# A change to a kernel

A Trainium2 kernel in raw Bass. Each change is traced through the code before it is run; then its result is given, and at the end why.

## The inputs

From the reference program:

~~~python
D_MODEL = 2048
BATCH = 1
SEQ = 256
DEPTH = 2
EPS = 1e-6
POOL_WINDOWS = (2, 4, 8, 16)
POOL_GROUPS = len(POOL_WINDOWS)
POOL_WIDTH = D_MODEL // 2
POOL_GC = POOL_WIDTH // POOL_GROUPS
DSA_HEADS = 16
DSA_HEAD_DIM = 64
DSA_WIDTH = DSA_HEADS * DSA_HEAD_DIM
IDX_HEADS = 16
IDX_DIM = 64
DSA_MAX_TOPK = 256
Q_BLOCK = 128
SWA_Q_HEADS = 32
SWA_KV_HEADS = 4
SWA_HEAD_DIM = 64
SWA_WIDTH = SWA_Q_HEADS * SWA_HEAD_DIM
WINDOW = 128
NUM_BUCKETS = 32
MAX_DISTANCE = 1024
BIAS_HEADS = 32
EVEN_SPLITS = (POOL_WIDTH, POOL_WIDTH,
               DSA_WIDTH, DSA_HEAD_DIM, DSA_HEAD_DIM,
               DSA_WIDTH,
               IDX_HEADS * IDX_DIM, IDX_DIM, IDX_HEADS)
EVEN_IN = sum(EVEN_SPLITS)
EVEN_OUT_IN = POOL_WIDTH + DSA_WIDTH
ODD_SPLITS = (SWA_WIDTH, SWA_KV_HEADS * SWA_HEAD_DIM, SWA_KV_HEADS * SWA_HEAD_DIM, SWA_WIDTH)
ODD_IN = sum(ODD_SPLITS)
DEPTH_2 = 1
N_HEADS = 8
HEAD_DIM = 128
ATTN_W = N_HEADS * HEAD_DIM
MOBA_BLOCK = 256
MOBA_TOPK = 3
LRU_CONV = 4
def setup_inputs(seed=0):
    out = dict(first_inputs(seed))
    for name, value in second_inputs(seed + 1).items():
        if name != "x":
            out[name + "_2"] = value
    return out
def setup_inputs(seed=0):
    import zlib
    import numpy as np
    out = dict(_drawn_inputs(seed))
    spreads = {}
    factors = {'even_norm': 2.721,
     'even_pool_scale': 5.976,
     'even_q_gain': 8.0,
     'even_k_gain': 8.0,
     'odd_norm': 8.0,
     'odd_q_gain': 8.0,
     'odd_k_gain': 8.0,
     'odd_sinks': 8.775,
     'norm_mix_g_2': 12.13,
     'gate_b_2': 30.915,
     'rel_table_2': 200.0,
     'lru_ba_2': 200.0,
     'lru_bx_2': 200.0,
     'norm_mlp_g_2': 110.139,
     'final_g_2': 21.78,
     'lru_conv_b_2': 64.0,
     'lru_lambda_2': 26.472,
     'w_attn_o_2': 7.786,
     'lru_conv_w_2': 8.0,
     'lru_wa_2': 8.0,
     'lru_wx_2': 8.0,
     'w_lru_o_2': 8.0}
    for name, (base, spread) in spreads.items():
        noise = np.random.default_rng([zlib.crc32(name.encode()), seed]).standard_normal(out[name].shape)
        drawn = base * np.exp(spread * noise) if base else spread * noise
        out[name] = jnp.asarray(drawn.astype(out[name].dtype))
    for name, factor in factors.items():
        out[name] = (out[name] * factor).astype(out[name].dtype)
    return out
~~~

## The kernel

This version passes the check below. Parts that the changes do not touch are left out, as marked.

~~~python
import math
from contextlib import ExitStack, contextmanager
import numpy as np
import concourse.bass as bass
from concourse import mybir
F32 = mybir.dt.float32
F32R = mybir.dt.float32r
ALU = mybir.AluOpType
ACT = mybir.ActivationFunctionType
AX_X = mybir.AxisListType.X
P = 128
T = 256
D = 2048
NT = D // P
HALF = NT // 2
# ... lines 16 to 18 left out
SUB = 1024
# ... lines 20 to 22 left out
HD = 64
# ... lines 24 to 27 left out
ROWS = 384
# ... lines 29 to 40 left out
L2_SUMS = (10, 20, 34, 52)
L2_VAR = (11, 21, 35, 52)
L2_ROOT = (11, 21, 35, 53)
# ... lines 44 to 49 stand in the diff
                  ("pool_scale", HALF), ("dsa_q", 1), ("dsa_k", 1), ("swa_q", 1), ("swa_k", 1),
                  ("gate_b", 3 * NT), ("conv_w", 4 * HALF), ("conv_b", HALF), ("ba", HALF),
                  ("bx", HALF), ("lam", HALF), ("sc_w", 3 * HALF), ("sinks", SWA_HEADS)):
    SMALL[_name] = N_SMALL
    N_SMALL += _n
class Count:
    def __init__(self, sem):
        self.sem, self.base, self.i, self.step = sem, 0, None, 0
    @property
    def value(self):
        return self.base if self.i is None else self.i * self.step + self.base
    def add(self, n=1):
        self.base += n
        return self.value
@contextmanager
def loop(eng, n, steps):
    starts = [c.base for c, _ in steps]
    with eng.Fori(0, n) as i:
        for c, step in steps:
            c.i, c.step = i, step
        yield i
    for (c, step), start in zip(steps, starts):
        assert c.base == start + step, (c.sem, c.base - start, step)
# ... lines 73 to 101 left out
DSA = Attention(DSA_HEADS, HD, 0, [L1_ATTEND + 2 + n for n in (0, 4, 7, 10, 14, 18, 21, 24)])
# ... lines 103 to 106 left out
BEFORE = {}
# ... lines 108 to 112 left out
def build(nc, x_in, w_in, small_in_dram, tables_in, onehot_in, const_in, out):
# ... lines 114 to 123 left out
    with ExitStack() as ctx:
        def sem(name):
            return ctx.enter_context(nc.semaphore(name))
        X = fixed("X", [P, NT, T])
# ... lines 128 to 136 left out
        S = fixed("S", [P, 8 * HALF, T])
        small = fixed("small", [P, N_SMALL])
        ident = fixed("ident", [P, P])
        ones = fixed("ones", [P, P])
        pair = fixed("pair", [P, 2])
        rs = fixed("rs", [P, T])
# ... lines 143 to 156 left out
        gg = fixed("gg", [P, 2])
# ... lines 158 to 161 left out
        def col(name, k=0, n=1):
            a = SMALL[name] + k
            return small[:, a:a + n]
# ... lines 165 to 167 left out
        ROWS_SB = view("ROWS_SB", [32, 3, ROWS], unit(7))
# ... lines 169 to 192 left out
        LRU_A = view("LRU_A", [P, HALF, T], gunit(3))
        LRU_A2 = view("LRU_A2", [P, HALF, T], pts_at)
        LRU_M = S[:, 24:32, :]
        XC = S[:, 56:64, :]
        SP8 = view("SP8", [P, 8, HALF], rq_at)
        MIX = S[:, 0:16, :]
        SG = S[:, 16:18, :]
        MT = S[:, 20:22, :]
        YT = S[:, 22:24, :]
        UT = S[:, 0:2, :]
        UU = S[:, 4:6, :]
        LAST_SQ = S[:, 8:12, :]
        LBUF = {a: view(f"L{n}", [P, 2, 4, T], o) for n, (a, o) in
                enumerate(((DSA, unit(7)), (SWA, unit(5)), (MOBA, gunit(2))))}
        BBUF = {a: view(f"B{n}", [P, 2, 4, T], o) for n, (a, o) in
                enumerate(((DSA, unit(6)), (SWA, unit(6)), (MOBA, unit(7))))}
        GP = ctx.enter_context(nc.psum_tensor("GP", [P, 2, 4, T], F32))
        LOG = ctx.enter_context(nc.psum_tensor("LOG", [P, 2, 512], F32))
        PT = ctx.enter_context(nc.psum_tensor("PT", [P, 4, P], F32))
        OP = ctx.enter_context(nc.psum_tensor("OP", [P, 512], F32))
        def gate_sums(gate, n):
            if gate == 0:
                return LOG[:, n // 2, (n % 2) * T:(n % 2 + 1) * T]
            return OP[:, (n % 2) * T:(n % 2 + 1) * T] if n >= 2 else PT[:, 2 * n:2 * n + 2, :].rearrange("p b q -> p (b q)")
        def halves_of(block):
            return GP[:, block % 2].rearrange("p (n h) t -> p n h t", h=2)
        raw_full = [sem(f"raw_full{k}") for k in range(AHEAD)]
        hi_ready, lo_ready, subs_used = sem("hi_ready"), sem("lo_ready"), sem("subs_used")
        psum_free, lo_taken = sem("psum_free"), sem("lo_taken")
        consts_in = sem("consts_in")
        small_in, sq0_ready = sem("small_in"), sem("sq0_ready")
        x_in_sem = [sem(f"x_in{k}") for k in range(4)]
        hh_ready, hl_ready = sem("hh_ready"), sem("hl_ready")
        gh_ready, gl_ready = sem("gh_ready"), sem("gl_ready")
        sq_ready, ssq_done = sem("sq_ready"), sem("ssq_done")
        var_ready, std_ready = sem("var_ready"), sem("std_ready")
        gate_ready = sem("gate_ready")
        dve_step, pool_step, act_step = sem("dve_step"), sem("pool_step"), sem("act_step")
        consts_set = sem("consts_set")
        rows_done, rows_copied, rows_stored = sem("rows_done"), sem("rows_copied"), sem("rows_stored")
        bias_in = [sem("bias_in0"), sem("bias_in1")]
        idx_ready, idx_free, relu_used = sem("idx_ready"), sem("idx_free"), sem("relu_used")
        score_ready, score_causal = sem("score_ready"), sem("score_causal")
        log_ready, log_free = sem("log_ready"), sem("log_free")
# ... lines 237 to 243 stand in the diff
        once = {n: sem(n) for n in (
            "va_transposed", "va_taken", "ksq1", "ksq1_summed", "q1_squared", "q1_summed",
            "dsa_operands", "silu_pool", "pooled", "pooled_hi", "pooled_lo",
            "v2_transposed", "v2_taken", "ksq2", "ksq2_summed",
            "v3_transposed0", "v3_transposed1", "v3_transposed2", "v3_transposed3",
# ... lines 249 to 268 stand in the diff
            pt_free = [None]
            def three(o, wh, wl, r2, start, stop):
                pe.matmul(o, wh, r2[:, 0, :], start=start, stop=False, skip_group_check=True)
                pe.matmul(o, wh, r2[:, 1, :], start=False, stop=False, skip_group_check=True)
                return pe.matmul(o, wl, r2[:, 0, :], start=False, stop=stop, skip_group_check=True)
            def take_high():
                pe.wait_ge(hi_ready, sub.value + 1)
                return sub.base % AHEAD
            def by_halves(o, w, r, start, stop):
                for m in range(2):
                    c = slice(HD * m, HD * m + HD)
                    mm = pe.matmul(o[c], w[:, c], r, start=start, stop=stop, skip_group_check=True)
                return mm
            def take_sub():
                pe.wait_ge(lo_ready, sub.value + 1)
                return sub.base % AHEAD
            def open_block():
                if blk.base >= 2:
                    pe.wait_ge(psum_free, blk.value - 1)
                blk.add()
                return blk.base - 1
            def gemm(R2, nkt=NT, k0=0, ready=None, tiles=None, tick=None):
# ... lines 291 to 338 left out
            def ssq(n):
                pe.wait_ge(sq_ready, n + 1)
                pe.matmul(OP[:, 0:T], ones[:, :], SQACC[:, 0, :], start=True, stop=False)
                pe.matmul(OP[:, 0:T], ones[:, :], SQACC[:, 1, :], start=False, stop=True)\
                  .then_inc(ssq_done, 1)
# ... lines 344 to 351 left out
            def attend(a, tick, q_of, k_of, v_of):
                u0, bank0, pk0, f0 = BEFORE[a]
                L = LBUF[a]
                for u, d, flush in reversed(a.due(tick)):
                    chunk, qt, _ = a.units[u]
                    nk, packs = P * (qt + 1), a.packs(u)
                    bank, pk, fl = bank0 + a.n_banks(u), pk0 + a.n_packs(u), f0 + a.n_flushes(u)
                    if d == 0:
# ... lines 360 to 362 left out
                        for m, b in turns if a.hd == HD else sorted(turns, key=lambda t: t[1]):
                            h = a.banks(u)[b][m]
                            mm = pe.matmul(LOG[:, (bank + b) % 2, m * nk:(m + 1) * nk],
# ... lines 366 to 373 left out
                    if d - 6 in range(len(packs)):
# ... lines 375 to 378 left out
                        for b, (h, kt) in enumerate(packs[k]):
                            c = (4 * (chunk % a.per) + h) * a.hd
                            mm = by_halves(OP[:, c:c + a.hd], pts[:, (pk + k) % 2, b * P:(b + 1) * P],
                                           v_of(4 * chunk + h, kt), start=(c == 0 and kt == 0), stop=(kt == qt))
                        mm.then_inc(pv_done, 1)
                    if flush == 2:
                        transposes([o_sb[:, b * P:(b + 1) * P] for b in range(4)],
                                   (o_ready, fl + 1), ot_ready, (ot_taken, fl + 1))
# ... lines 387 to 398 stand in the diff
                if n == 0:
                    pe.wait_ge(psum_free, 5)
                if n >= 2:
# ... lines 402 to 404 left out
                for m, h0 in enumerate(even):
                    for b in range(2):
                        h, r = h0 + b, slice(HD * b, HD * b + HD)
                        mm = pe.matmul(LOG[:, b, m * nk:(m + 1) * nk],
                                       S[r, h // 2, qt * P:(qt + 1) * P], IKT[r, 0:nk],
                                       start=True, stop=True, skip_group_check=True)
# ... lines 411 to 422 stand in the diff
                      .then_inc(once["ksq1_summed"], 1)
                if n - L1_INDEX - 1 in range(0, 12, 2):
                    index(n - L1_INDEX - 1)
                if n == L1_QUERIES + 2:
                    pe.wait_ge(once["q1_squared"], 1)
                    pe.wait_ge(idx_free, 12)
                    for qt in range(2):
                        for t in range(HALF):
                            c = DSA_HEADS * qt + 2 * t
                            mm = by_halves(LOG[:, 1, c:c + 2], SQ1[:, t, qt * P:(qt + 1) * P], pair[:, :],
# ... lines 433 to 441 left out
            for half in range(2):
# ... lines 443 to 447 left out
                for g in range(2):
                    for k in range(2):
                        for n in range(2):
                            c = slice(n * P, (n + 1) * P)
# ... lines 452 to 507 left out
            def lru_gates(half):
# ... lines 509 to 515 left out
                for gate in range(2):
                    for n in range(4):
                        c = slice((4 * gate + n) * P, (4 * gate + n + 1) * P)
# ... lines 519 to 526 left out
            for B2, k0, ready in ((G2, 0, (gl_ready, 18)), (G2, HALF, (gl_ready, 19)),
                                  (SC2, 0, (once["sc_lo1"], 1))):
                pe.wait_ge(*ready)
                with loop(pe, 4, [(sub, 3 * AHEAD), (blk, 4)]):
                    for _ in range(2):
# ... lines 532 to 538 left out
            ssq(3)
# ... lines 540 to 542 left out
            for g in range(4):
                if g:
                    gemms(2, H2)
                gemm(G2, ready=(gl_ready, 27 + 8 * g, 2))
                for b in range(3):
                    gemm(G2)
# ... lines 549 to 556 stand in the diff
        @block.scalar
        def _(act):
            sub, blk = Count(hi_ready), Count(psum_free)
            raw = [Count(raw_full[k]) for k in range(AHEAD)]
            gr, var, mix, used = Count(gate_ready), Count(var_ready), Count(mix_ready), Count(subs_used)
            rounds = [(sub, 16), (blk, 4), (used, 16)] + [(c, 16 * 4) for c in raw]
            def splits(n, tick=None):
                for j in range(n):
                    slot = sub.base % AHEAD
                    act.wait_ge(raw_full[slot], raw[slot].add(16))
                    if sub.i is not None or sub.base >= AHEAD:
                        act.wait_ge(subs_used, sub.value - (AHEAD - 1))
                    act.activation(WH[:, slot], RAW[:, slot], ACT.Copy).then_inc(hi_ready, 1)
                    sub.add()
                    if tick:
# ... lines 572 to 577 stand in the diff
                blk.add()
                act.activation(LO[:, :, :], halves_of(blk.base - 1)[:, :, 1, :], ACT.Copy).then_inc(lo_taken, 1)
            def wide_splits(n, tick=None):
                splits(n, tick)
                used.add(n)
                blk.add()
# ... lines 584 to 588 left out
            def h_hi(gain, t0, n, ready):
                act.wait_ge(*ready)
                for k in range(n):
                    act.activation(HH[:, bass.ds(t0 + k, 1), :], X[:, bass.ds(t0 + k, 1), :], ACT.Copy,
                                   scale=small[:, bass.ds(t0 + (SMALL[gain] + k), 1)]).then_inc(hh_ready, 1)
            def paired_residual_blocks(gain, tick):
                wide_splits(14, tick)
                first = (psum_free, blk.value)
                splits(1)
                h_hi(gain, 0, 4, first)
                splits(1)
                used.add(2)
                blk.add()
                second = (psum_free, blk.value)
                splits(2)
                h_hi(gain, 4, 4, second)
                splits(2)
                used.add(4)
                blk.add()
                h_hi(gain, 8, 2, (psum_free, blk.value))
                for t0 in (10, 12, 14):
                    wide_splits(4)
                    h_hi(gain, t0, 2, (psum_free, blk.value))
            def residual_blocks(gain):
                with loop(act, 2, rounds) as i:
                    for b in range(4):
                        wide_splits(4)
                        h_hi(gain, 8 * i + 2 * b, 2, (psum_free, blk.value))
            def attend(a, tick):
                u0, _, pk0, f0 = BEFORE[a]
                L = LBUF[a]
                due = [(u, d, flush, a.units[u][0], a.units[u][1], f0 + a.n_flushes(u))
                       for u, d, flush in a.due(tick)]
                for u, d, flush, chunk, qt, fl in due:
                    if d - 5 in range(len(a.packs(u))):
# ... lines 624 to 627 left out
                        act.activation(pts[:, k % 2, :].rearrange("p (b q) -> p b q", b=4), PT[:, :, :],
                                       ACT.Copy).then_inc(pt_taken, 1)
                    if flush == 2:
# ... lines 631 to 633 left out
                        act.activation(TF[:, :].rearrange("p (b q) -> p b q", b=4), PT[:, :, :],
                                       ACT.Copy).then_inc(ot_taken, 1)
                for u, d, flush, chunk, qt, fl in due:
                    if d == 3:
# ... lines 638 to 642 left out
                        for h in range(4):
                            ins = act.activation(L[:, u % 2, h, 0:nk], L[:, u % 2, h, 0:nk], ACT.Exp,
                                                 bias=neg_max[:, u % 4, h:h + 1],
                                                 accum_out=sums[:, fl % 2, c + h:c + h + 1])
                        ins.then_inc(p_ready, 1)
                for u, d, flush, chunk, qt, fl in due:
                    if flush == a.high_at(u):
                        t0 = 4 * (a.n_flushes(u) // 2) + (HALF if a is DSA else 0)
# ... lines 651 to 677 stand in the diff
                    act.wait_ge(idx_ready, k + 1)
                    if k >= 2:
                        act.wait_ge(relu_used, k - 1)
                    act.activation(RELU[:, k % 2, :], LOG[:, k % 2, :], ACT.Relu).then_inc(idx_free, 1)
                if n == L1_QUERIES:
                    act.wait_ge(psum_free, 9)
                    act.activation(SQ1[:, :, :], S[:, HALF:2 * HALF, :], ACT.Square).then_inc(once["q1_squared"], 1)
# ... lines 685 to 692 left out
                if n == L1_POOL - 5:
                    act.wait_ge(once["pooled"], 1)
                    act.activation(GH[:, 0:8, :], S[:, 0:8, :], ACT.Copy).then_inc(once["pooled_hi"], 1)
# ... lines 696 to 700 left out
            for b in range(20):
                block_splits(lambda j: tick1(4 * b + j))
            for half in range(2):
                wide_splits(1, lambda j: tick1(L1_POOL + half))
                act.wait_ge(psum_free, blk.value)
                act.activation(GH[:, 4 * half:4 * half + 4, :], S[:, 24 + 4 * half:28 + 4 * half, :], ACT.Copy)\
                   .then_inc(gh_ready, 1)
            paired_residual_blocks("g_odd", lambda j: tick1(L1_POOL + 2 + j))
            block_splits()
            token_root()
            block_splits()
            def tick2(n):
                if n == 2:
                    act.wait_ge(psum_free, L1_BLOCKS + 1)
                    act.activation(KSQ2[:, :, :], KV2[:, 0:2, :], ACT.Square).then_inc(once["ksq2"], 1)
                if n == 5:
                    root(TF[:, :].rearrange("p (a t) -> p a t", a=2), o_sb[:, :].rearrange("p (a t) -> p a t", a=2))
                if n + 1 in L2_SUMS:
# ... lines 719 to 722 left out
                    act.activation(SQ2[:, :, :], S[:, 4 * j:4 * j + 4, :], ACT.Square).then_inc(q2_squared, 1)
# ... lines 724 to 734 left out
            block_splits()
            token_root()
            for b in range(3):
                block_splits()
            with loop(act, 2, rounds):
                for _ in range(4):
                    block_splits()
            def lru_sigmoids(gate, half):
                dst, b = ((LRU_M, "ba"), (LRU_I, "bx"))[gate]
                for n in range(4):
                    t = 4 * half + n
                    ins = act.activation(dst[:, t, :], gate_sums(gate, n), ACT.Sigmoid, bias=col(b, t))
                return ins
            def sc_hi(half):
                act.wait_ge(once[f"sc_ready{half}"], 1)
                t = slice(4 * half, 4 * half + 4)
                act.activation(SCH[:, t, :], S[:, 16 + 4 * half:20 + 4 * half, :], ACT.Copy)\
                   .then_inc(once[f"sc_hi{half}"], 1)
            def tick3(n):
                attend(MOBA, n)
                if n == L3_CONV + 16:
                    act.wait_ge(once["xc_ready"], 1)
                    act.activation(XCH[:, :, :], XC, ACT.Copy).then_inc(once["xc_hi"], 1)
# ... lines 758 to 764 left out
                    lru_sigmoids(1, 0).then_inc(once["lru_taken"], 1)
                if n == L3_GATES + 8:
                    act.wait_ge(subs_used, lru_subs[1])
# ... lines 768 to 774 stand in the diff
                        ins = act.activation(LRU_A[:, t, :], LRU_M[:, t, :], ACT.Exp, scale=SP8[:, 6, t:t + 1])
                    if n == L3_LRU:
                        ins.then_inc(once["decays"], 1)
# ... lines 778 to 781 left out
                if n == L3_LRU + 2:
                    act.activation(LRU_A2[:, :, :], LRU_A[:, :, :], ACT.Square).then_inc(once["a_squared"], 1)
# ... lines 784 to 790 left out
                if n == L3_LRU + 17:
                    act.wait_ge(once["lru_ready"], 1)
                    act.activation(GH[:, 8:16, :], S[:, 32:40, :], ACT.Copy).then_inc(gh_ready, 1)
# ... lines 794 to 796 left out
            for b in range(20):
                block_splits(lambda j: tick3(4 * b + j))
                if 4 * b + 4 in (L3_GATES, L3_GATES + 8):
                    splits(1)
# ... lines 801 to 803 left out
            for branch in range(3):
                last = branch == 2
                steps = [(sub, 12), (blk, 4), (used, 12)] + [(c, 16 * 3) for c in raw] + [(mix, 2)] * last
                with loop(act, 4, steps) as i:
                    for b in range(2):
                        block_splits()
                        act.wait_ge(psum_free, blk.value)
                        for k in range(2):
                            t = 4 * i + (2 * b + k + SMALL["gate_b"] + NT * branch)
                            ins = act.activation(SG[:, k, :], MT[:, k, :], ACT.Sigmoid,
                                                 bias=small[:, bass.ds(t, 1)])
                        ins.then_inc(gate_ready, 1)
                        block_splits(subs=2)
                        if last:
                            t = bass.ds(4 * i + 2 * b, 2)
                            act.wait_ge(mix_ready, mix.add())
                            act.activation(GH[:, t, :], MIX[:, t, :], ACT.Copy).then_inc(gh_ready, 1)
            residual_blocks("g_mlp")
            def hidden_hi(t0):
                act.wait_ge(psum_free, blk.value)
                act.activation(GH[:, bass.ds(t0, 2), :], UT, ACT.Square)
                act.activation(UU, UT, ACT.Square).then_inc(gh_ready, 1)
            for g in range(4):
                if g == 0:
                    block_splits()
                    token_root()
                    hidden_hi(0)
                    for b in range(1, 8):
                        block_splits()
                        hidden_hi(2 * b)
                else:
                    with loop(act, 2, rounds) as i:
                        for b in range(4):
                            block_splits()
                            hidden_hi(8 * i + 2 * b)
                if g < 3:
                    with loop(act, 2, rounds):
# ... lines 841 to 849 stand in the diff
            sub, used, blk = Count(lo_ready), Count(subs_used), Count(psum_free)
            hh, gh, gr, steps_n = Count(hh_ready), Count(gh_ready), Count(gate_ready), Count(dve_step)
            std, lo = Count(std_ready), Count(lo_taken)
            adds = [(sub, 16), (used, 16), (blk, 4), (steps_n, 4)]
            rounds = adds + [(lo, 4)]
            def splits(n, tick=None):
                for j in range(n):
                    slot = sub.base % AHEAD
                    dve.wait_ge(hi_ready, sub.value + 1)
                    dve.tensor_tensor(WL[:, slot], RAW[:, slot], WH[:, slot].bitcast(F32), ALU.subtract)\
                       .then_inc(lo_ready, 1)
                    sub.add()
                    if tick:
                        tick(j)
            def step(ins):
                ins.then_inc(dve_step, 1)
                dve.wait_ge(dve_step, steps_n.add())
            def block_done(n):
                dve.wait_ge(subs_used, used.add(n))
                blk.add()
                return GP[:, (blk.base - 1) % 2]
            def whole(dst, n=4):
                used.add(n)
                dve.wait_ge(lo_taken, lo.add())
                blk.add()
                return dve.tensor_tensor(dst, halves_of(blk.base - 1)[:, :, 0, :], LO[:, :, :], ALU.add)
            def rs_of(n):
                return rs[:, None, :].to_broadcast([P, n, T])
            def times_rs(dst):
                step(whole(dst))
                dve.tensor_tensor(dst, dst, rs_of(2), ALU.mult).then_inc(psum_free, 1)
# ... lines 881 to 906 left out
            def add_wide_residual(t0, subs):
                ps = block_done(subs)
                for k in (0, 2):
                    s = slice(t0 + k, t0 + k + 2)
                    ins = dve.tensor_tensor(X[:, s, :], ps[:, k:k + 2], X[:, s, :], ALU.add)
                ins.then_inc(psum_free, 1)
            def add_residual(t0):
# ... lines 914 to 916 left out
                dve.tensor_tensor(X[:, s, :], ps[:, :, 1, :], X[:, s, :], ALU.add).then_inc(psum_free, 1)
# ... lines 918 to 942 left out
            def attend(a, tick, scale, gate=None, mask=None):
                u0, bank0, pk0, f0 = BEFORE[a]
                L, B = LBUF[a], BBUF[a]
# ... lines 946 to 948 left out
                for u, d, flush, chunk, qt, fl in due:
                    if flush == a.high_at(u) + 1:
                        t0 = 4 * (a.n_flushes(u) // 2) + (HALF if a is DSA else 0)
# ... lines 952 to 975 left out
                for u, d, flush, chunk, qt, fl in due:
                    if d == 1:
# ... lines 978 to 983 left out
                        for heads in a.banks(u):
                            dve.wait_ge(log_ready, bank + 1)
                            for m, h in enumerate(heads):
                                ins = dve.scalar_tensor_tensor(
                                    out=L[:, u % 2, h, 0:nk], in0=LOG[:, bank % 2, m * nk:(m + 1) * nk],
                                    scalar=scale(4 * chunk + h, qt), in1=B[:, gc % 2, h, nk - 1::-1],
                                    op0=ALU.mult, op1=ALU.add)
                            ins.then_inc(log_free, 1)
# ... lines 992 to 997 left out
                        ins = dve.tensor_reduce(nm, L[:, u % 2, :, 0:nk], AX_X, ALU.max, negate=True)
                        if a is SWA:
                            step(ins)
                            sink = col("sinks", 4 * chunk, 4)
                            step(dve.scalar_tensor_tensor(out=nm, in0=sink, scalar=-1.0, in1=nm,
                                                          op0=ALU.mult, op1=ALU.min))
                            ins = dve.tensor_tensor(sink_d[:, u % 4, :], sink, nm, ALU.add)
                        ins.then_inc(max_ready, 1)
# ... lines 1006 to 1020 stand in the diff
            for a in range(2):
                ins = dve.tensor_copy(IKT[HD * a:HD * a + HD, :], EB[0:HD, :])
            ins.then_inc(psum_free, 1)
            def scores(n):
# ... lines 1025 to 1028 left out
                for m, h in enumerate(heads):
# ... lines 1030 to 1032 left out
                        step(dve.tensor_scalar(score, relu, w, None, ALU.mult))
                    else:
                        step(dve.scalar_tensor_tensor(out=score, in0=relu, scalar=w, in1=score,
# ... lines 1036 to 1051 stand in the diff
                                                       scalar=gg[0:HD, 0:1], in1=RK1[0:HD, :], op0=ALU.mult,
                                                       op1=ALU.mult)
                    step(ins)
# ... lines 1055 to 1059 left out
                if n == L1_QUERIES + 4:
                    rsqrt(LOG[:, 1, 0:32], HD, TF[:, 0:32], TF[:, T:T + 32], rq[:, 0:32], (once["q1_summed"], 1))
# ... lines 1062 to 1079 left out
            for b in range(20):
                splits(4, lambda j: tick1(4 * b + j))
                t0 = 8 * (0, 1, 3, 2, 4)[b // 4] + 2 * (b % 4)
                times_rs(S[:, t0:t0 + 2, :])
            for half in range(2):
                splits(1, lambda j: tick1(L1_POOL + half))
                ps = block_done(1)
                dve.wait_ge(once["silu_pool"], half + 1)
                for k in range(4):
                    t = 4 * half + k
                    ins = dve.scalar_tensor_tensor(out=S[:, 24 + t, :], in0=ps[:, k], scalar=col("pool_scale", t),
                                                   in1=S[:, 32 + t, :], op0=ALU.mult, op1=ALU.mult)
                ins.then_inc(psum_free, 1)
# ... lines 1093 to 1129 left out
            for b in range(16):
                splits(4, lambda j: tick2(4 * b + j))
                name = L2_ORDER[b // 2]
                t0 = 4 * int(name[1]) + (NT if name[0] == "g" else 0) + 2 * (b % 2)
# ... lines 1134 to 1144 left out
            def taps(dst, src, t, name, n, bias=None):
                w = col(name, HALF * (n - 1) + t)
                if bias is None:
                    ins = dve.tensor_scalar(dst, src, w, None, ALU.mult)
                else:
                    ins = dve.tensor_scalar(dst, src, w, col(bias, t), ALU.mult, ALU.add)
                for d in range(1, n):
                    step(ins)
                    ins = dve.scalar_tensor_tensor(out=dst[:, d:], in0=src[:, 0:T - d],
# ... lines 1154 to 1186 left out
            def tick3(n):
# ... lines 1188 to 1193 left out
                if k in range(0, 16, 2):
                    ins = taps(XC[:, k // 2, :], S[:, 24 + k // 2, :], k // 2, "conv_w", 4, "conv_b")
                    if k == 14:
                        ins.then_inc(once["xc_ready"], 1)
# ... lines 1198 to 1227 left out
                if k == 16:
                    dve.wait_ge(once["gelu_ready"], 1)
                    dve.tensor_tensor(S[:, 32:40, :], S[:, 32:40, :], S[:, 24:32, :], ALU.mult)\
                       .then_inc(once["lru_ready"], 1)
# ... lines 1232 to 1242 left out
            for branch in range(3):
# ... lines 1244 to 1246 left out
                with loop(dve, 4, steps) as i:
                    for b in range(2):
# ... lines 1249 to 1251 left out
                        splits(2)
                        whole(YT, 2).then_inc(psum_free, 1)
                        dve.wait_ge(psum_free, blk.value)
# ... lines 1255 to 1259 left out
                        ins = dve.tensor_tensor(mix, mix, YT, ALU.add)
                        if last:
                            ins.then_inc(mix_ready, 1)
                            g_lo(GL[:, bass.ds(4 * i + 2 * b, 2), :], mix, GH[:, bass.ds(4 * i + 2 * b, 2), :])
            residual_blocks("g_mlp")
            def hidden(t0):
                step(whole(UT))
                dve.scalar_tensor_tensor(out=UT, in0=UT, scalar=0.0, in1=rs_of(2), op0=ALU.max, op1=ALU.mult)\
                   .then_inc(psum_free, 1)
                g_lo(GL[:, bass.ds(t0, 2), :], UU, GH[:, bass.ds(t0, 2), :])
            for g in range(4):
                if g == 0:
                    splits(4)
                    token_norm(3)
                    hidden(0)
                    for b in range(1, 8):
                        splits(4)
                        hidden(2 * b)
                else:
                    with loop(dve, 2, rounds + [(gh, 4)]) as i:
                        for b in range(4):
                            splits(4)
                            hidden(8 * i + 2 * b)
                if g < 3:
                    with loop(dve, 2, adds) as i:
# ... lines 1285 to 1299 stand in the diff
            def step(ins):
                ins.then_inc(pool_step, 1)
                pool.wait_ge(pool_step, steps_n.add())
            def squares(n, ready, groups=4):
                if n:
                    pool.wait_ge(ssq_done, n)
                for j in range(groups):
                    pool.wait_ge(*ready(j))
                    for k in range(4 * j, 4 * j + 4, 2):
                        x = X[:, k:k + 2, :]
# ... lines 1310 to 1315 left out
            def load_biases(a, chunks):
                for chunk in chunks:
# ... lines 1318 to 1323 left out
                    src = bass.AP(bias_rows, (a.row0 + 4 * chunk) * ROWS, [[1, P], [ROWS, 4], [1, T]])
                    pool.dma_start(BBUF[a][:, gc % 2], src).then_inc(bias_in[gc % 2], 16)
            step(pool.memset(ones[:, :], 1.0))
# ... lines 1327 to 1329 left out
            pool.sem_inc(consts_set, 1)
            pool.wait_ge(rows_copied, 1)
            for k, a in enumerate((DSA, SWA, MOBA)):
                pool.dma_start(bias_rows.ap()[a.row0:a.row0 + a.heads, :], ROWS_SB[0:a.heads, k, :])\
# ... lines 1334 to 1394 left out
def weight_stream(a):
# ... lines 1396 to 1399 left out
    subs = [keys.reshape(4, 4, P, 256).transpose(0, 2, 1, 3).reshape(4, P, SUB)]
# ... lines 1401 to 1423 left out
    return np.concatenate(subs, axis=0)
def tiles(v):
    return np.asarray(v, np.float32).reshape(-1, P).T
def kernel(**a):
# ... lines 1428 to 1431 left out
    small = np.concatenate(
# ... lines 1433 to 1448 left out
    ins = [nc.dram_tensor(n, v.shape, F32, kind="ExternalInput").ap() for n, v in arrays.items()]
# ... lines 1450 to 1454 left out
~~~

## The check

Each version is built for the chip and then run in the instruction-level simulator with its race detector on. The run must end, and the outputs must be finite and agree with the reference within bounds. A version can fail by a data race, a semaphore race, a deadlock, NaN or inf, wrong values, a read of memory that it has not written, or a refusal by the build. The simulator fills memory that was never written with NaN and refuses most reads of bytes that still belong to an earlier tile. The race detector takes semaphore waits and drains, with what follows from them, as order. Queue order serves between TensorE's matmuls and transposes, except in the row-tile case below; on another engine it does not order a compute instruction's write after an earlier compute instruction's read, whatever the distance. It also counts as data races, when nothing orders them, two engines on one PSUM bank and 32-partition quadrant, reads included; two matmuls from different row tiles of one tiling mode into one bank and quadrant; and two Pool instructions in which different Q7 cores both read or both write the same 16 partitions, the cores being counted from each operand's start partition. A wait on an engine's compute instruction covers its earlier compute instructions. Most reads of SBUF or PSUM bytes last written under another tensor's name are refused, padding included.

## Change 1, to the kernel above

~~~diff
--- before.py
+++ after.py
@@ -44,6 +44,8 @@
 L2_START = (13, 27, 41, 55)
 L3_CONV, L3_GATES, L3_LRU, L3_SC = 28, 48, 59, 48
 L1_OUT_TILES = (8, 9, 10, 11, 0, 1, 2, 3, 4, 5, 6, 7, 12, 13, 14, 15)
+LAST = ((0, 4), (4, 4), (8, 4), (12, 2), (14, 2))
+WARM = 24
 SMALL = {}
 N_SMALL = 0
 for _name, _n in (("g_even", NT), ("g_odd", NT), ("g_mix", NT), ("g_mlp", NT), ("g_final", NT),
@@ -237,7 +239,7 @@
         max_ready, p_ready = sem("max_ready"), sem("p_ready")
         pt_ready, pt_taken, pv_done = sem("pt_ready"), sem("pt_taken"), sem("pv_done")
         o_ready, ot_ready, ot_taken, gated = sem("o_ready"), sem("ot_ready"), sem("ot_taken"), sem("gated")
-        out_ready, out_done = sem("out_ready"), sem("out_done")
+        out_ready, out_done, last_squares = sem("out_ready"), sem("out_done"), sem("last_squares")
         mix_ready = sem("mix_ready")
         q2_squared, q2_summed, q2_taken = sem("q2_squared"), sem("q2_summed"), sem("q2_taken")
         silu1, silu2, kv_head_ready = sem("silu1"), sem("silu2"), sem("kv_head_ready")
@@ -249,20 +251,21 @@
             "v3_taken0", "v3_taken1", "v3_taken2", "v3_taken3",
             "sc_ready0", "sc_hi0", "sc_lo0", "sc_ready1", "sc_hi1", "sc_lo1", "xc_ready", "xc_hi", "xc_lo", "abs_lam", "exp_lam",
             "sp_ready", "lru_taken", "decays", "a_squared", "m2_ready", "mult_ready", "gelu_ready",
-            "lru_ready", "last_squares")}
+            "lru_ready")}
         block = ctx.enter_context(nc.Block())
         @block.sync
         def _(sp):
             for k in range(AHEAD):
+                sp.dma_start(X[:, 4 * k:4 * k + 4, :], x_in[:, 4 * k:4 * k + 4, :]).then_inc(x_in_sem[k], 16)
                 sp.dma_start(RAW[:, k, :], w_in[k]).then_inc(raw_full[k], 16)
             with sp.Fori(1, n_subs // AHEAD) as i:
                 for k in range(AHEAD):
                     sp.wait_ge(lo_ready, AHEAD * i + (k + 1 - AHEAD))
                     sp.dma_start(RAW[:, k, :], w_in[AHEAD * i + k]).then_inc(raw_full[k], 16)
-            for n in range(4):
+            for n, (t, k) in enumerate(LAST):
                 sp.wait_ge(out_ready, n + 1)
-                sp.dma_start(out[:, 4 * n:4 * n + 4, :], S[:, 16 + 4 * n:20 + 4 * n, :]).then_inc(out_done, 16)
-            sp.wait_ge(out_done, 64)
+                sp.dma_start(out[:, t:t + k, :], S[:, 16 + t:16 + t + k, :]).then_inc(out_done, 16)
+            sp.wait_ge(out_done, 16 * len(LAST))
         @block.tensor
         def _(pe):
             sub, blk = Count(subs_used), Count(psum_free)
@@ -387,12 +390,13 @@
             def bias_tables():
                 pe.wait_ge(consts_in, 16 * 4)
                 pe.wait_ge(psum_free, 1)
-                for k, o in enumerate((LOG[0:32, 0, 0:ROWS], LOG[0:32, 1, 0:ROWS], OP[0:32, 0:ROWS])):
+                for k, o in enumerate((LOG[0:32, 0, 0:ROWS], LOG[32:64, 1, 0:ROWS], OP[64:96, 0:ROWS])):
                     mm = pe.matmul(o, TABS[0:33, 32 * k:32 * k + 32], ONEHOT[0:33, k, :], start=True, stop=True)
                 mm.then_inc(rows_done, 1)
+            pe.wait_ge(consts_set, 1)
+            for _ in range(WARM):
+                pe.matmul(OP[:, 0:P], ones[:, :], ones[:, :], start=True, stop=True)
             gemm(H2, tiles=0)
-            pe.wait_ge(consts_set, 1)
-            ssq(0)
             def half_rows(tile_of):
                 return lambda h, qt: S[HD * (h % 2):HD * (h % 2) + HD, tile_of(h), qt * P:(qt + 1) * P]
             def index(n):
@@ -411,12 +415,14 @@
                         if m == len(even) - 1:
                             mm.then_inc(idx_ready, 1)
             def tick1(n):
-                if n == 2:
+                if n == 0:
+                    ssq(0)
+                if n == 4:
                     bias_tables()
-                if n == 3:
+                if n == 5:
                     transposes([(EA, EB)[b // 2][:, (b % 2) * P:(b % 2 + 1) * P] for b in range(4)],
                                (psum_free, 1), once["va_transposed"], (once["va_taken"], 1))
-                if n == 5:
+                if n == 7:
                     pe.wait_ge(once["ksq1"], 1)
                     pe.wait_ge(rows_copied, 1)
                     pe.matmul(LOG[:, 0, 0:T], ones[0:HD, :], KSQ1[0:HD, :], start=True, stop=True)\
@@ -549,8 +555,8 @@
                 gemms(1, G2)
             pe.wait_ge(sq_ready, 5)
             for k in range(6):
-                if k == 2:
-                    pe.wait_ge(once["last_squares"], 1)
+                if k in (2, 4):
+                    pe.wait_ge(last_squares, k // 2)
                 src = SQACC[:, k, :] if k < 2 else LAST_SQ[:, k - 2, :]
                 mm = pe.matmul(OP[:, 0:T], ones[:, :], src, start=(k == 0), stop=(k == 5))
             mm.then_inc(ssq_done, 1)
@@ -572,6 +578,8 @@
                         tick(j)
             def block_splits(tick=None, subs=4):
                 splits(subs, tick)
+                leave_low(subs)
+            def leave_low(subs):
                 act.wait_ge(subs_used, used.add(subs))
                 if blk.base:
                     act.wait_ge(psum_free, blk.value)
@@ -651,27 +659,32 @@
                         act.wait_ge(ot_taken if a is MOBA else gated, fl + 1)
                         act.activation(GH[:, t0:t0 + 4, qt * P:(qt + 1) * P],
                                        TF[:, :].rearrange("p (b q) -> p b q", b=4), ACT.Copy).then_inc(gh_ready, 1)
-            act.dma_start(small[:, :], small_in_dram).then_inc(small_in, 16)
-            for n in range(4):
-                act.dma_start(X[:, 4 * n:4 * n + 4, :], x_in[:, 4 * n:4 * n + 4, :]).then_inc(x_in_sem[n], 16)
+            act.dma_start(small[:, 0:NT], small_in_dram[:, 0:NT]).then_inc(small_in, 16)
+            act.wait_ge(consts_set, 1)
+            act.activation(gg[:, 0:1], ones[:, 0:1], ACT.Copy).then_inc(act_step, 1)
             act.dma_start(TABS[:, :], tables_in).then_inc(consts_in, 16)
             act.dma_start(ONEHOT[:, :, :], onehot_in).then_inc(consts_in, 16)
             act.dma_start(ident[:, :], const_in[:, 0:P]).then_inc(consts_in, 16)
             act.dma_start(INV[:, :, :], const_in[:, P:P + 64].rearrange("p (g t) -> p g t", g=4))\
                .then_inc(consts_in, 16)
+            act.dma_start(small[:, NT:], small_in_dram[:, NT:]).then_inc(small_in, 16)
             act.wait_ge(small_in, 16)
             for n in range(4):
-                t = slice(4 * n, 4 * n + 4)
                 h_hi("g_even", 4 * n, 4, (x_in_sem[n], 16))
                 splits(1)
-                act.activation(S[:, 16 + 4 * n:20 + 4 * n, :], X[:, t, :], ACT.Square).then_inc(sq0_ready, 1)
-            block_splits()
+            for n in range(4):
+                act.activation(S[:, 16 + 4 * n:20 + 4 * n, :], X[:, 4 * n:4 * n + 4, :], ACT.Square)\
+                   .then_inc(sq0_ready, 1)
+                if n % 2:
+                    splits(1)
+            splits(2)
+            leave_low(4)
             token_root()
             def tick1(n):
-                if n == 2:
+                if n == 4:
                     act.wait_ge(psum_free, 1)
                     act.activation(KSQ1[0:HD, :], EA[0:HD, :], ACT.Square).then_inc(once["ksq1"], 1)
-                if n == 6:
+                if n == 8:
                     root(TF[:, 0:T], TF[:, T:])
                 if n - L1_INDEX - 1 in range(12):
                     k = n - L1_INDEX - 1
@@ -768,7 +781,7 @@
                     lru_sigmoids(0, 1)
                 if n == L3_GATES + 9:
                     lru_sigmoids(1, 1).then_inc(act_step, 1)
-                    act.wait_ge(act_step, 1)
+                    act.wait_ge(act_step, 2)
                     act.wait_ge(once["sp_ready"], 1)
                 if n in (L3_LRU - 1, L3_LRU):
                     for t in range(4 * (n - L3_LRU + 1), 4 * (n - L3_LRU + 2)):
@@ -841,9 +854,10 @@
                         for _ in range(4):
                             wide_splits(4)
             splits(n_subs - sub.base)
-            blk.add(8)
-            act.wait_ge(psum_free, blk.value)
-            act.activation(LAST_SQ, X[:, 12:16, :], ACT.Square).then_inc(once["last_squares"], 1)
+            blk.add(6)
+            for t in (0, 2):
+                act.wait_ge(psum_free, blk.add())
+                act.activation(LAST_SQ[:, t:t + 2, :], X[:, 12 + t:14 + t, :], ACT.Square).then_inc(last_squares, 1)
             token_root()
         @block.vector
         def _(dve):
@@ -1006,15 +1020,18 @@
             for n in range(4):
                 h_lo("g_even", 4 * n, 4)
                 splits(1)
-            dve.wait_ge(sq0_ready, 4)
             for k in (16, 24):
+                dve.wait_ge(sq0_ready, 2 * (k // 8) - 2)
                 step(dve.tensor_tensor(S[:, k:k + 4, :], S[:, k:k + 4, :], S[:, k + 4:k + 8, :], ALU.add))
+                if k == 16:
+                    splits(1)
             step(dve.tensor_tensor(S[:, 16:20, :], S[:, 16:20, :], S[:, 24:28, :], ALU.add))
             dve.tensor_tensor(SQACC[:, :, :], S[:, 16:18, :], S[:, 18:20, :], ALU.add).then_inc(sq_ready, 1)
-            dve.wait_ge(small_in, 16)
+            splits(1)
+            dve.wait_ge(small_in, 32)
             dve.tensor_tensor(gg[:, 0:1], col("dsa_q"), col("dsa_k"), ALU.mult)
             step(dve.tensor_tensor(gg[:, 1:2], col("swa_q"), col("swa_k"), ALU.mult))
-            splits(4)
+            splits(2)
             token_norm(0)
             step(whole(S[:, 40:42, :]))
             step(dve.tensor_tensor(S[:, 40:42, :], S[:, 40:42, :], rs_of(2), ALU.mult))
@@ -1036,16 +1053,17 @@
                                                       op0=ALU.mult, op1=ALU.add))
                 dve.sem_inc(relu_used, 1)
             def tick1(n):
-                if n == 3:
+                if n == 5:
                     dve.wait_ge(rows_done, 1)
-                    dve.tensor_copy(ROWS_SB[:, 0:2, :], LOG[0:32, :, 0:ROWS])
-                    dve.tensor_copy(ROWS_SB[:, 2, :], OP[0:32, 0:ROWS]).then_inc(rows_copied, 1)
-                if n == 4:
+                    dve.tensor_copy(ROWS_SB[:, 0, :], LOG[0:32, 0, 0:ROWS])
+                    dve.tensor_copy(ROWS_SB[:, 1, :], LOG[32:64, 1, 0:ROWS])
+                    dve.tensor_copy(ROWS_SB[:, 2, :], OP[64:96, 0:ROWS]).then_inc(rows_copied, 1)
+                if n == 6:
                     dve.wait_ge(once["va_transposed"], 1)
                     dve.tensor_copy(V1[:, :, :], PT[:, 0:2, :])
                     dve.tensor_scalar(IW[:, :, :], PT[:, 2:4, :], DSA_HEADS ** -0.5 * HD ** -0.5, None, ALU.mult)\
                        .then_inc(once["va_taken"], 1)
-                if n == 6:
+                if n == 8:
                     rsqrt(LOG[:, 0, 0:T], HD, TF[:, 0:T], TF[:, T:], RK1[:, :], (once["ksq1_summed"], 1))
                     for a in range(2):
                         ins = dve.scalar_tensor_tensor(out=KT1[HD * a:HD * a + HD, :], in0=EA[0:HD, :],
@@ -1285,15 +1303,21 @@
                         for b in range(4):
                             splits(4)
                             add_residual(8 * i + 2 * b)
+            def last_gain(t0):
+                for t in (t0, t0 + 1):
+                    ins = dve.tensor_scalar(S[:, 16 + t, :], X[:, t, :], col("g_final", t), None, ALU.mult)
+                return ins
             for b in range(8):
                 splits(min(4, n_subs - sub.base))
                 add_residual(2 * b)
+                if b:
+                    last_gain(2 * b - 2)
+            dve.wait_ge(psum_free, blk.value)
+            step(last_gain(14))
             token_norm(4)
-            for t in range(NT):
-                ins = dve.scalar_tensor_tensor(out=S[:, 16 + t, :], in0=X[:, t, :], scalar=col("g_final", t),
-                                               in1=rs[:, :], op0=ALU.mult, op1=ALU.mult)
-                if t % 4 == 3:
-                    ins.then_inc(out_ready, 1)
+            for t, k in LAST:
+                s = S[:, 16 + t:16 + t + k, :]
+                dve.tensor_tensor(s, s, rs_of(k), ALU.mult).then_inc(out_ready, 1)
         @block.gpsimd
         def _(pool):
             steps_n = Count(pool_step)
~~~

### Trace

1. Hunks in order.
 - Constants: `LAST` (4+4+4+2+2 = 16 tiles) and `WARM = 24`.
 - Semaphores: `last_squares` becomes a counter and leaves `once`.
 - SP: X loads join the RAW loads; output goes out in five pieces, with a final wait of 80.
 - PE: `bias_tables` writes LOG[0:32,0], LOG[32:64,1] and OP[64:96]; 24 warm-up matmuls write OP; `ssq(0)` moves to tick 0, and the early ticks move by two.
 - PE tail: two waits on `last_squares`.
 - ACT: `leave_low` is split out; `small` is loaded by two DMAs on `small_in`; a `gg` activation increments `act_step`; the start is reordered; the later `act_step` wait becomes 2; LAST_SQ is done in halves.
 - DVE: start reordered, `small_in` wait of 32, row copies from three quadrants, `last_gain` in the final loop, five closing multiplies.

2. SP loads. AHEAD is 4, since `(sub, 3 * AHEAD)` stands where ACT counts 12. So `x_in_sem[k]` for k = 0..3 matches four X groups of four tiles, one increment of 16 each. `h_hi(..., (x_in_sem[n], 16))` waits on each. The outputs add 5 × 16 = 80 = `16 * len(LAST)`, and that wait takes the full sum, so mixing of increments cannot matter there.

3. Bias rows. Can the new output partitions be illegal? The stationary slice is 33 × 32 and the outputs start at 32 and 64, both legal column-tile starts. The row tile is the same for all three, and the three banks differ. DVE's copies read PSUM quadrants 1 and 2 and write SBUF partitions 0 to 31; each has a single tensor input. `dve.wait_ge(rows_done, 1)` is on the last matmul, which covers the earlier two. These accesses hold.

4. Warm-up. `pe.wait_ge(consts_set, 1)` precedes it, and Pool issues `sem_inc(consts_set, 1)` after `step(pool.memset(ones...))`, whose step waits for completion. OP[:, 0:128] is then overwritten by `ssq(0)` with start=True; both are TensorE, in queue order. DVE reads OP only after `ssq_done`.

5. Start counts and deadlock. DVE splits 4+1+1+2 = 8; ACT splits 4+1+1+2 = 8, as before the change (4+4). ACT's split 4 needs subs_used 1, met by block 0 once DVE has done sub 0. DVE's k=16 waits sq0_ready 2, and k=24 waits 4. ACT produces 2 squares, split 4, 2 squares, split 5, then 6 and 7. Split 7 needs subs_used 4, which block 0 alone supplies. `ssq(0)` at tick 0 of the next block needs sq_ready 1; DVE reaches it after split 4, needing nothing from block 1. `leave_low(4)` waits subs_used 4, then `token_root` needs that ssq. No cycle shows in the printed lines; the gemm's tick placement is left out.

6. Shifted ticks. PE tick 4 waits psum_free 1, given by DVE's IKT copy before its tick loop. DVE tick 5 follows split 13, for which ACT needs subs_used 10; PE ticks 4 and 5 wait only on psum_free 1. PE tick 7 needs rows_copied (DVE tick 5) and ksq1 (ACT tick 4). DVE tick 8 needs ksq1_summed from tick 7. `index(0)` waits psum_free 5, which DVE reaches after the b=3 block, later than tick 8's read of LOG[:,0]. Closed.

7. `small_in`. ACT issues `act.dma_start(small[:, 0:NT], ...).then_inc(small_in, 16)`, then, after the `consts_set` wait and the table loads, `act.dma_start(small[:, NT:], ...).then_inc(small_in, 16)`, then `act.wait_ge(small_in, 16)`. Does 16 mean that the first DMA has landed? Both are in flight at the wait; nothing waits on `small_in` between them. Each has 128 partitions, so each spreads over 16 engines with one increment apiece. The total can reach 32, and 16 can be made of, say, 10 from the first and 6 from the second.

8. Could the shared ACT queue order them? On the Trainium skill's DMA page, completion is not FIFO per issuing engine, and two in-flight DMAs sharing a semaphore can let a wait pass before the earlier one has landed. The `consts_set` wait between them orders only the Pool memset. The four `consts_in` DMAs have their own semaphore, awaited only at 64. So nothing closes it. The guarded read is `scale=small[:, ...]` of "g_even", columns 0 to 15, exactly the first DMA's bytes. Formerly `small_in` had one DMA, so 16 was exact.

9. DVE's `wait_ge(small_in, 32)` is sound for the rest. ACT's later reads of columns NT onward follow psum_free values that DVE gives after that wait.

10. `gg` and `act_step`. ACT writes gg[:,0:1]; DVE later overwrites it after `sq0_ready` 4, set by a later ACT instruction, which covers the write. The count is 1 from here plus 1 at L3, and the wait is 2: consistent among printed uses.

11. `last_gain(2b-2)` reads X written by DVE one iteration earlier. Is that read ordered? `adds` counts `(steps_n, 4)` for four blocks, so `add_residual` holds one `step`; the step of `add_residual(2b)` waits on a DVE instruction later than the earlier X write, covering it. For tiles 14 and 15 there is `dve.wait_ge(psum_free, blk.value)`, and `step(last_gain(14))` covers all S writes before the in-place multiplies. Whether Pool's `squares` use S[16:32] as scratch lies in left-out lines.

12. LAST_SQ: blk.add(6), then waits for the 7th and 8th blocks, which are tiles 12–13 and 14–15. PE waits `last_squares` 1 at k=2 and 2 at k=4, matching halves. Closed.

13. Weighing: the one fault found is the wait of 16 on `small_in`, which increments of two unordered DMAs can meet. It sits at the very start, is present in the order structure on every schedule, and precedes the gain read that would be the data race behind it. The forecast is a semaphore race, with some doubt about how the detector treats two DMAs of one queue.

Verdict before the run: it fails with a semaphore race (chance of passing: 17 in 100).

### Result

The version failed with a semaphore race.

~~~text
SemaphoreRace: Activation (I-13221) waits for semaphore $110 small_in >= 16, which can be met by Activation (I-13212) (incremented it to 16) and also by Activation (I-13219) (incremented it to 32): on hardware the wait may pass after either.
~~~

## Trying a fix

Steps 7 and 8 found it: I-13212 and I-13219 match the loads of small[:, 0:NT] and small[:, NT:], and I-13221 is ACT's wait for 16. The second load must start after that wait; this needs no new semaphore and leaves DVE's 32 exact.

~~~diff
--- before.py
+++ after.py
@@ -668,6 +668,6 @@
             act.dma_start(INV[:, :, :], const_in[:, P:P + 64].rearrange("p (g t) -> p g t", g=4))\
                .then_inc(consts_in, 16)
+            act.wait_ge(small_in, 16)
             act.dma_start(small[:, NT:], small_in_dram[:, NT:]).then_inc(small_in, 16)
-            act.wait_ge(small_in, 16)
             for n in range(4):
                 h_hi("g_even", 4 * n, 4, (x_in_sem[n], 16))
~~~

ACT now issues the second load only after the count of 16, which the first load alone can supply, so its increments are ordered after both the wait and the counted increments. DVE's wait for 32 takes both loads in full. No count changes, and the first load depends on nothing new, so no deadlock arises. The remaining risk is a fault that the early race hid, such as Pool scratch in S under the earlier `last_gain` writes, likely absent. Chance of passing: 77 in 100.

The patched version passed the check.

The run shows that the race is gone and that the check finds no other fault behind it; the patched version was not run on a chip. It is a cure: 16 can come from the first load alone. "The second load must start after that wait" is too strong, as a semaphore of its own for the first load would also do. The patch gives up the overlap of the two loads. The forecast's Pool scratch was a guess at left-out lines.

## Why change 1 failed

A wait for a partial count, placed after two DMAs on one semaphore have been issued, does not say which has landed. The rule comes from the message, and the Trainium skill's DMA page states the same hazard. Before the change a single DMA raised `small_in`, so 16 was exact. On a chip `h_hi("g_even", ...)` could read gain columns that have not landed, giving wrong values; not run.

The trace in hindsight. The forecast was right, and steps 7 and 8 decided it. Recounted: 5 × 16 = 80, 8 splits, `act_step` 2 and 16 + 16 = 32 all hold. Step 6 is false in a detail: it says that PE ticks 4 and 5 wait only on `psum_free` 1, but `bias_tables` at tick 4 also has `pe.wait_ge(consts_in, 16 * 4)`. ACT issues those four DMAs before its first split, so no cycle follows and the forecast is not affected. The result settles the doubt in step 13 over two DMAs of one queue: the detector objects. Step 9's reading of DVE's 32 as sound is borne out by the patched version, which keeps that wait and passes. Step 2 took AHEAD as 4 by inference; steps 5, 10 and 11 rested partly on left-out lines, and the patched version keeps what they examined.

To carry over. When one DMA is split in two, check every wait on its semaphore: a wait for a partial count placed after both are issued does not say which has landed, so issue the second load after that wait, or give each load awaited separately its own semaphore.
